# A change to a kernel

A Trainium2 kernel in raw Bass. Each change is traced through the code before it is run; then its result is given, and at the end why.

## The inputs

From the reference program:

~~~python
D_MODEL = 1024
BATCH = 1
SEQ = 256
DEPTH = 2
GRID_W = 64
CTX_LEN = 256
HEADS_A = 4
HD_A = 64
VD_A = 2 * HD_A
WIDTH_A = HEADS_A * VD_A
HEADS_B = 4
KV_HEADS_B = 2
REP_B = HEADS_B // KV_HEADS_B
HD_B = 64
WIDTH_B = HEADS_B * HD_B
WINDOW = 128
BLOCK = 128
CONV_CH = 256
CONV_K = 31
MIX_WIDTH = WIDTH_A + WIDTH_B + CONV_CH
SEG_QA = HEADS_A * 2 * HD_A
SEG_KA = HEADS_A * 2 * HD_A
SEG_VA = HEADS_A * VD_A
SEG_QB = HEADS_B * HD_B
SEG_KB = KV_HEADS_B * HD_B
SEG_VB = KV_HEADS_B * HD_B
SEG_UC = 2 * CONV_CH
IN_WIDTH = SEG_QA + SEG_KA + SEG_VA + SEG_QB + SEG_KB + SEG_VB + SEG_UC
SPLIT_POINTS = (SEG_QA,
                SEG_QA + SEG_KA,
                SEG_QA + SEG_KA + SEG_VA,
                SEG_QA + SEG_KA + SEG_VA + SEG_QB,
                SEG_QA + SEG_KA + SEG_VA + SEG_QB + SEG_KB,
                SEG_QA + SEG_KA + SEG_VA + SEG_QB + SEG_KB + SEG_VB)
N_EXPERTS = 16
N_GROUPS = 4
EXPERTS_PER_GROUP = N_EXPERTS // N_GROUPS
TOP_K = 2
def setup_inputs(seed: int = 0) -> dict:
    key = jax.random.key(seed)
    ks = jax.random.split(key, 24)
    D = D_MODEL
    def nrm(k, shape, s):
        return jax.random.normal(k, shape, jnp.float32) * s
    return {
        'x': nrm(ks[0], (BATCH, SEQ, D), 1.0),
        'c': nrm(ks[1], (BATCH, D), 1.0),
        'ctx': nrm(ks[2], (BATCH, CTX_LEN, D), 1.0),
        'c_ctx': nrm(ks[3], (D,), 1.0),
        'w_ada': nrm(ks[4], (DEPTH, D, 6 * D), 0.5 * D ** -0.5),
        'b_ada': nrm(ks[5], (DEPTH, 6 * D), 0.02),
        'g_mix': 1.0 + nrm(ks[6], (DEPTH, D), 0.05),
        'w_in': nrm(ks[7], (DEPTH, D, IN_WIDTH), D ** -0.5),
        'diff_lambda': nrm(ks[8], (DEPTH, 4, HD_A), 0.1),
        'diff_norm_g': 1.0 + nrm(ks[9], (DEPTH, VD_A), 0.05),
        'attn_sink': nrm(ks[10], (DEPTH, HEADS_B), 0.5),
        'conv_w': nrm(ks[11], (DEPTH, CONV_K, CONV_CH), CONV_K ** -0.5),
        'conv_b': nrm(ks[12], (DEPTH, CONV_CH), 0.02),
        'conv_ln_g': 1.0 + nrm(ks[13], (DEPTH, CONV_CH), 0.05),
        'conv_ln_b': nrm(ks[14], (DEPTH, CONV_CH), 0.02),
        'w_out': nrm(ks[15], (DEPTH, MIX_WIDTH, D), MIX_WIDTH ** -0.5),
        'g_ffn': 1.0 + nrm(ks[16], (DEPTH, D), 0.05),
        'router_w': nrm(ks[17], (D, N_EXPERTS), D ** -0.5),
        'router_bias': nrm(ks[18], (N_EXPERTS,), 0.01),
        'w1': nrm(ks[19], (DEPTH, N_EXPERTS, D, EXPERT_FF), D ** -0.5),
        'w3': nrm(ks[20], (DEPTH, N_EXPERTS, D, EXPERT_FF), D ** -0.5),
        'w2': nrm(ks[21], (DEPTH, N_EXPERTS, EXPERT_FF, D), EXPERT_FF ** -0.5),
        'g_final': 1.0 + nrm(ks[22], (D,), 0.05),
    }
def setup_inputs(seed=0):
    import zlib
    import numpy as np
    out = dict(_drawn_inputs(seed))
    spreads = {}
    factors = {'diff_lambda': 2.881,
     'attn_sink': 25.563,
     'conv_b': 6.345,
     'conv_ln_g': 3.389,
     'conv_ln_b': 8.0,
     'diff_norm_g': 3.422}
    for name, (base, spread) in spreads.items():
        noise = np.random.default_rng([zlib.crc32(name.encode()), seed]).standard_normal(out[name].shape)
        drawn = base * np.exp(spread * noise) if base else spread * noise
        out[name] = jnp.asarray(drawn.astype(out[name].dtype))
    for name, factor in factors.items():
        out[name] = (out[name] * factor).astype(out[name].dtype)
    return out
~~~

## The kernel

This version passes the check below. Parts that the changes do not touch are left out, as marked.

~~~python
import itertools
import math
from contextlib import ExitStack
import concourse.bass as bass
import numpy as np
from concourse import mybir
P = 128
D = 1024
KD = D // P
S_LAT = 256
S_CTX = 256
TOK = S_LAT + S_CTX
# ... lines 13 to 26 left out
NW = D // NG
# ... lines 28 to 35 left out
CHUNK = 512
QUADS = 6 * D // CHUNK // 4
OUT_N = D // CHUNK
# ... lines 39 to 70 left out
def constants(inputs):
# ... lines 72 to 85 left out
        cos, sin = np.cos(ang), np.sin(ang)
        c[:, C_ROPE + t * 128:C_ROPE + t * 128 + 64] = np.stack([cos, cos], 2).reshape(P, 64)
        c[:, C_ROPE + t * 128 + 64:C_ROPE + t * 128 + 128] = np.stack([-sin, sin], 2).reshape(P, 64)
        k = np.arange(S_LAT)
        c[:, C_MASK + t * 256:C_MASK + (t + 1) * 256] = np.where(np.abs(q[:, None] - k) <= WINDOW, 0.0, -BIG * HD ** 0.5)
    c[:, C_I16:C_I16 + 16] = np.arange(16)
    c[:, C_I4:C_I4 + 4] = np.arange(4)
    c[:, C_TOK:C_TOK + TILES] = r[:, None] + P * np.arange(TILES)
    c[:, C_SLOT:C_SLOT + P] = r % SLOT
    c[:, C_COL:C_COL + CB] = np.arange(CB)
    e = np.arange(E_N)
# ... lines 97 to 102 stand in the diff
    def put(key, banks=range(8), bank=None):
        if bank is None:
            name = tuple(banks)
            bank = name[turn.get(name, 0) % len(name)]
# ... lines 107 to 122 stand in the diff
            if prev:
                put(("inT", l) + prev)
            prev = job if is_staged(job) else None
            if quad_after(l, job):
                put(("ada",) + quad_after(l, job))
            if job in SUMS_AFTER:
                put((SUMS_AFTER[job], l))
        if prev:
            put(("inT", l) + prev)
        for step in attention_steps(l):
            if step[0] == "S":
                for m in range(2):
                    put(("S", l, step[1], m), bank=2 * (step[1] % 2) + m)
            elif step[0] == "T":
                put(("T", l, step[1]), (4, 5))
            elif step[0] == "O":
                put(("O", l, step[1]), bank=6)
            elif step[0] == "A":
                if step[2] == 0:
                    put(("ada", 1, step[1]), bank=7)
            elif step[0] == "W":
                if step[3] == 0:
                    put(("wo", l) + step[1:3], bank=7)
            elif step[0] == "C":
                put(("modc", 1), (4, 5))
            else:
                put(("MA", l, step[1]), (4, 5))
                put(("MB", l, step[1]), (4, 5))
        for step in route_steps(l):
            if step[0] == "W":
                put(("wo", l) + step[1:])
            elif step[0] == "T":
                for h in range(2):
                    put(("h2T", l, step[1], h))
            else:
                put(("rt", l, step[1]))
        put(("rk", l))
        put(("tb", l))
# ... lines 161 to 189 left out
def front_units(l):
    out = [("ada", 0, j) for j in range(4)] if l == 0 else [("ada",) + (LATE[0], 4 * LATE[1] + j) for j in range(4)]
    for seg in ("uc", "ka", "b", "va", "qa"):
        out.append((seg,))
        job = [j for j in in_jobs(l) if j[0] == seg][-1]
        if quad_after(l, job):
            la, q = quad_after(l, job)
            out += [("ada", la, 4 * q + j) for j in range(4)]
    if l == 0:
        out += [("ada", 1, 4 * q + j) for q in range(QUADS) if q != LATE[1] for j in range(4)]
# ... lines 200 to 202 left out
def t_jobs(l):
    return [(n, m) for n, (_, u) in enumerate(units_of(l)) for m in range(1 if u < BLK_A else 2)]
def attention_steps(l):
# ... lines 206 to 208 left out
    dense = ([("A", q) for q in range(QUADS) if q != LATE[1]] if l == 0 else []) + [("W", i, h) for i in range(nq - 1) for h in range(OUT_N)]
    heads_out, k = set(), 0
    out = [("S", 0), ("S", 1)]
    def fill(count):
        nonlocal k
        while count and dense and (dense[0][0] == "A" or dense[0][1] in heads_out):
# ... lines 215 to 220 left out
    for n in range(len(units)):
# ... lines 222 to 224 left out
        out += [("T", x) for x, (a, _) in enumerate(tj) if a == n]
        out += [("O", x) for x, (a, _) in enumerate(tj) if a == n - 1]
# ... lines 227 to 231 left out
    out += [("O", x) for x, (a, _) in enumerate(tj) if a == len(units) - 1]
# ... lines 233 to 242 left out
def hybrid_moe_kernel(nc, A):
# ... lines 244 to 247 left out
    with ctx:
# ... lines 249 to 252 left out
        def sems(name, n):
            return [sem(f"{name}_{k}") for k in range(n)]
        ring = sb("ring", [P, RING, KD, CHUNK])
# ... lines 256 to 307 left out
        def mst_of(key):
            l_, q = key
            if l_ == 0:
                return gate[:, 0 if q == 0 else 1, 0:CHUNK]
            return bias12[:, 1] if key == LATE else acc[:, 0 if q == 0 else 1, 0:CHUNK]
# ... lines 313 to 356 left out
        xg = cut(2 * NW)
# ... lines 358 to 369 left out
        UNIT = KD * CHUNK
# ... lines 371 to 376 left out
        ps = ctx.enter_context(nc.psum_tensor("ps", [P, 8, CHUNK], fp32))
# ... lines 378 to 380 left out
        yD = [nc.dram_tensor(f"expert_rows_{l}", [2 * routed(l), D], fp32).ap() for l in range(DEPTH)]
        full = sems("bank_full", 8)
        evict = sems("bank_evicted", 8)
        ring_full = sems("ring_full", RING + EXTRA)
        ring_free = sems("ring_free", RING + EXTRA)
        cst_in = sem("constants_in")
        par_in = sem("parameters_in")
        x_in = sem("x_in")
        c_silu = sem("c_silu")
        setup = sem("setup_done")
        lam_sum = sem("lambda_sums")
        lam_exp = sem("lambda_exps")
        phase = sem("phase")
        c_in = sem("c_in")
        bias_in = sems("bias_in", 2)
        mod_sb = sem("mod_rows_made")
        mod_out = {(l, q): sem(f"mod_rows_stored_{l}_{q}") for l in range(DEPTH) for q in (1, 2)}
        ss_done = sem("squares_summed")
        rs_done = sem("rstd_made")
        y_done = sem("normed")
        ab_done = sem("columns_made")
        pads = sem("pads_zero")
        g_exp = sem("conv_gate_exp")
        cv_d = sem("conv_done")
        ln_d = sem("ln_centred")
        ln_sq = sem("ln_squares")
        ln_v = sem("ln_variance")
        ln_r = sem("ln_rstd")
        ln_n = sem("ln_normed")
        ln_e = sem("ln_exp")
        nm_done = sems("negmax", DEPTH)
        pr_done = sems("probs", DEPTH)
        o_ss = sems("head_squares", DEPTH)
        o_rs = sems("head_rstd", DEPTH)
        o_done = sems("heads_normed", DEPTH)
        gate_in = sems("gate_in", DEPTH)
        gate2_in = sem("ffn_gate_in")
        bc_in = sems("ffn_rows_in", DEPTH)
        bc_done = sems("ffn_scale_made", DEPTH)
        x_add = sems("residual_added", DEPTH)
        ss2 = sems("squares2", DEPTH)
        rs2 = sems("rstd2", DEPTH)
        h2_done = sems("h2_made", DEPTH)
        h2_out = sems("h2_stored", DEPTH)
        m_done = sem("choices_made")
        pl_done = sem("slots_made")
        oh_done = sems("slot_choices_made", DEPTH)
        nb_ready = sem("counts_ready")
        gath = [sems(f"tokens_gathered_{l}", 2) for l in range(DEPTH)]
        xs_rdy = sems("tokens_copied", DEPTH)
        xt_full = sems("xT_product", DEPTH)
        xt_rdy = sems("xT_copied", DEPTH)
        gt_full = sems("gT_product", DEPTH)
        gt_rdy = sems("gT_copied", DEPTH)
        w13_full = sems("w13_product", DEPTH)
        si_rdy = sems("silu_made", DEPTH)
        g_rdy = sems("hidden_made", DEPTH)
        w2_full = sems("w2_product", DEPTH)
        y_rdy = sems("y_copied", DEPTH)
        scat = [sems(f"y_scattered_{l}", 2) for l in range(DEPTH)]
        dve_passed = sem("dve_waits_passed")
        y_in = sems("y_in", TILES)
        comb = sems("y_added", DEPTH)
        pool_chain = sem("pool_chain")
        gidx_set = sems("gather_rows_set", DEPTH)
        sidx_set = sems("scatter_rows_set", DEPTH)
# ... lines 447 to 461 left out
            b, u = PLAN[key]
            e.wait_ge(full[b], u + 1)
        def taken(ins, key):
            ins.then_inc(evict[PLAN[key][0]], 1)
        def wait_taken(e, key):
            b, u = PLAN[key]
            e.wait_ge(evict[b], u + 1)
        def barrier(e, n):
            e.drain().then_inc(phase, 1)
            e.wait_ge(phase, 4 * n)
        def hold(e, semaphore, value, passed):
# ... lines 473 to 479 stand in the diff
        MODS = [(l, q) for l in range(DEPTH) for q in range(QUADS) if (l, q) != LATE] + [LATE]
        def bias_of(n):
            return bias0 if n == 0 else bias12[:, n % 2] if n < QUADS else G[:, 1, 0:CHUNK] if MODS[n] != LATE else bias12[:, 0]
        IN_COL = {"qa": 0, "ka": 1, "va": 2, "b": 3, "uc": 4}
        FRONT, EXPERTS = ring_plan()
        extra = [HT[:].rearrange("p k t -> p (k t)"), area[:, U7_AT:U7_AT + UNIT]]
        def unit_of_slot(x):
            return ring[:, x] if x < RING else extra[x - RING].rearrange("p (k n) -> p k n", k=KD)
        def unit_of_ada(x):
            return ring[:, x].rearrange("p k n -> p (k n)").rearrange("p (k n) -> p k n", k=2)
        def w2_of_slot(x):
# ... lines 491 to 503 left out
        def expert_uses(l, e, x, turn=0):
            return EXPERTS[l][1][x] + e // GROUPS + turn
        def pieces(x):
            return 2 if x == RING + EXTRA - 1 else 1
        def landed(l, e, x, turn=0):
            return 16 * pieces(x) * (expert_uses(l, e, x, turn) + 1)
# ... lines 510 to 516 left out
        w_ada_v = A["w_ada"].rearrange("l (k p) n -> l p k n", p=P)
        w_in_v = A["w_in"].rearrange("l (k p) n -> l p k n", p=P)
        w_out_v = A["w_out"].rearrange("l (k p) n -> l p k n", p=P)
        w13_v = [A[w].rearrange("l e (p k) n -> l e p k n", p=P) for w in ("w1", "w3")]
        w2_v = A["w2"].rearrange("l e (a p k) n -> l e p a k n", p=P, a=2)
        block = ctx.enter_context(nc.Block())
        @block.sync
        def _(sp):
            def load(l, n, src):
                if use(l, n):
                    sp.wait_ge(ring_free[slot(l, n)], use(l, n))
                dst = unit_of_ada(slot(l, n)) if n[0] == "ada" else ring[:, slot(l, n)]
                sp.dma_start(dst, src).then_inc(ring_full[slot(l, n)], 16)
            sp.dma_start(X[:, 0:2], A["x"].rearrange("b (t p) d -> p (b t) d", p=P)).then_inc(x_in, 16)
            sp.dma_start(X[:, 2:4], A["ctx"].rearrange("b (t p) d -> p (b t) d", p=P)).then_inc(x_in, 16)
            for l in range(DEPTH):
                for name in front_units(l):
                    if l and name == ("ada", l, 4 * LATE[1] + 3):
                        sp.wait_ge(y_in[1], 16 * l)
                    if name[0] == "ada":
                        q, j = divmod(name[2], 4)
                        src = w_ada_v[name[1], :, 2 * j:2 * j + 2, q * 4 * CHUNK:(q + 1) * 4 * CHUNK]
                    elif name[0] == "out":
                        src = w_out_v[l, :, :, name[1] * CHUNK:(name[1] + 1) * CHUNK]
                    else:
                        src = w_in_v[l, :, :, IN_COL[name[0]] * CHUNK:(IN_COL[name[0]] + 1) * CHUNK]
                    load(l, name, src)
                def load_expert(e, turn, at_e):
                    for w, x in enumerate(expert_slots(l, e)):
                        if isinstance(turn, int) and e == 1 and w == 0 and l == 0:
                            sp.wait_ge(h2_done[l], routed(l) // P)
                        if isinstance(turn, int) and e == 2 and w == 0:
                            sp.wait_ge(x_add[l], routed(l) // P)
                        if isinstance(turn, int) and e == 2 and w == (1 if l < DEPTH - 1 else 2):
                            sp.wait_ge(phase, 4 * bar(l, 4))
                            sp.wait_ge(h2_out[l], 16 * (routed(l) // P))
                            sp.wait_ge(gath[l][0], 16)
                        n = expert_uses(l, e, x, turn)
                        if not (isinstance(turn, int) and e < 2):
                            y, ey = (expert_slots(l, e - 1)[w + 1], e - 1) if w < 2 else (expert_slots(l, e)[0], e)
                            hold(sp, ring_full[y], landed(l, ey, y, turn), sp_passed)
# ... lines 558 to 572 left out
                for cnd in range(routed(l) // S_LAT):
                    sp.dma_start(gate[:, cnd], modD[l, cnd:cnd + 1, 5 * D:6 * D].broadcast_to([P, D])).then_inc(gate2_in, 16)
        @block.gpsimd
        def _(pool):
            g = nc.gpsimd
            chain = [0]
            def link(ins):
                chain[0] += 1
                ins.then_inc(pool_chain, 1)
                pool.wait_ge(pool_chain, chain[0])
            g.memset(half[:], -0.5)
            g.memset(SC[:], 0.0)
            pool.drain().then_inc(setup, 1)
            def rsqrt(out, s_, m_, n):
                link(g.tensor_scalar(m_, s_, 1.0 / n, EPS, ALU.mult, ALU.add))
                return g.tensor_tensor(out, m_, half[:].to_broadcast(list(out.shape)), ALU.pow)
            def pass_barrier(n):
                pool.sem_inc(phase, 1)
                pool.wait_ge(phase, 4 * n)
            def load_bias(n):
                l_, q = MODS[n]
                for j in range(4):
                    col = (4 * q + j) * CHUNK
                    pool.dma_start(bias_of(n)[32 * j:32 * j + 32, :],
                                   A["b_ada"][l_:l_ + 1, col:col + CHUNK].broadcast_to([32, CHUNK])).then_inc(bias_in[n % 2], 16)
            def store_mod(n):
                l_, q = MODS[n]
                for j in range(4):
                    col = (4 * q + j) * CHUNK
                    pool.dma_start(modD[l_, :, col:col + CHUNK], mst_of(MODS[n])[32 * j:32 * j + 2, :]).then_inc(mod_out[MODS[n]], 16)
            def load_ffn_rows(l):
                if l == 0:
                    x = EXPERTS[l][0][1][0]
                    pool.wait_ge(ring_free[x], EXPERTS[l][1][x])
                for cnd in range(2 if l == 0 else 1):
                    for v in range(2):
                        pool.dma_start(ffn_rows(l, cnd)[:, v], modD[l, cnd:cnd + 1, (3 + v) * D:(4 + v) * D].broadcast_to([P, D])).then_inc(bc_in[l], 16)
                pool.dma_start(ffn_gain(l), A["g_ffn"][l:l + 1, :].broadcast_to([P, D])).then_inc(bc_in[l], 16)
            for l in range(DEPTH):
                nq = TILES if l == 0 else 2
                conds = 2 if l == 0 else 1
                if l == 0:
                    load_bias(0)
                if l == 0:
# ... lines 617 to 623 stand in the diff
                    load_bias(1)
                    load_bias(2)
                    for n in range(1, QUADS):
                        pool.wait_ge(mod_sb, n + 1)
                        store_mod(n)
                else:
                    pool.wait_ge(mod_sb, MODS.index(LATE) + 1)
                    store_mod(MODS.index(LATE))
                    pool.wait_ge(mod_out[LATE], 64)
                pass_barrier(bar(l, 2))
                for q in range(1, QUADS):
# ... lines 635 to 637 left out
                for cnd in range(conds):
                    pool.dma_start(gate[:, cnd], modD[l, cnd:cnd + 1, 2 * D:3 * D].broadcast_to([P, D])).then_inc(gate_in[l], 16)
                if l == 0:
                    pool.wait_ge(mod_sb, QUADS + 1)
                    load_bias(QUADS + 1)
                else:
                    load_ffn_rows(l)
                for i in range(nq):
                    if l == 0 and i == 1:
                        pool.wait_ge(mod_sb, QUADS + 2)
                        store_mod(QUADS + 1)
                        pool.wait_ge(ab_done, 2)
                        pool.wait_ge(mod_out[1, 2], 64)
# ... lines 651 to 661 stand in the diff
                h2_rows = h2D[l].rearrange("t (q n) -> (t q) n", q=NG)
                y_rows = yD[l].rearrange("t (q n) -> (t q) n", q=NG)
                def gather(n, r, made_=0):
                    if not isinstance(n, int) or n >= 2:
                        hold(pool, xs_rdy[l], n - 1, pool_passed)
                    at_ = gidx[r]
                    if isinstance(n, int) and n < PEEL:
                        at_ = TG[:, n:n + 1]
                    else:
                        g.tensor_copy(at_, TG[:, bass.ds(n, 1)]).then_inc(gidx_set[l], 1)
                        hold(pool, gidx_set[l], made_ + 1, pool_passed)
                    pool.indirect_dma_start(xg[:, r * NW:(r + 1) * NW], None, h2_rows, bass.IndirectOffsetOnAxis(ap=at_, axis=0),
# ... lines 674 to 699 left out
                pass_barrier(bar(l, 5))
                if l + 1 == LATE[0]:
                    load_bias(MODS.index(LATE))
                if l == DEPTH - 1:
                    pool.dma_start(GFIN, A["g_final"].rearrange("(a n) -> a n", a=1).broadcast_to([P, D])).then_inc(fin_g, 16)
# ... lines 705 to 707 left out
                if l == DEPTH - 1:
                    barrier(pool, bar(l, 6))
        @block.scalar
        def _(act):
            s = nc.scalar
            act.dma_start(CR[0:8, :], A["c"].rearrange("b (r n) -> (b r) n", n=P)).then_inc(c_in, 16)
            act.dma_start(CR[8:16, :], A["c_ctx"].rearrange("(r n) -> r n", n=P)).then_inc(c_in, 16)
            act.dma_start(cst[:], A["cst"]).then_inc(cst_in, 16)
            act.dma_start(rows_in, A["rows"]).then_inc(par_in, 16)
            act.wait_ge(c_in, 32)
            s.activation(CRS[0:16, :], CR[0:16, :], ACT.Silu).then_inc(c_silu, 1)
            for l in range(DEPTH):
                nq = TILES if l == 0 else 2
                n_ln = TOK if l == 0 else S_LAT
                if l == 0:
                    act.wait_ge(x_in, 32)
                    for t in range(TILES):
                        s.activation(YS[:, t], X[:, t], ACT.Square, accum_out=ss[:, t:t + 1]).then_inc(ss_done, 1)
# ... lines 726 to 732 stand in the diff
                    for a in range(2):
# ... lines 734 to 740 stand in the diff
                    if k >= 2:
                        wait_made(act, ("inT", l) + staged[k - 2])
                def copy_T(job):
                    seg, t = job
                    key = ("inT", l) + job
                    wait_made(act, key)
                    src = bank(key).rearrange("p (b t) -> p b t", b=4)
                    cols = slice(t * P, (t + 1) * P)
                    if seg == "b":
                        if t < 2 or l == 0:
                            s.activation(qT[:, 4:6, cols], src[:, 0:2], ACT.Identity)
# ... lines 752 to 796 left out
                barrier(act, bar(l, 2))
                units, tj = units_of(l), t_jobs(l)
                def exps(n):
# ... lines 800 to 803 left out
                    prior = [k for k, (a, _) in enumerate(tj) if a == n - 2]
# ... lines 805 to 829 left out
                    taken(s.activation(HT[:, 0:4, cols], bank(("MA", l, i)).rearrange("p (b t) -> p b t", b=4), ACT.Identity,
                                       scale=NC[:, l, 4:5]), ("MA", l, i))
                    wait_made(act, ("MB", l, i))
                    taken(s.activation(HT[:, 4:6, cols], bank(("MB", l, i))[:, 0:256].rearrange("p (b t) -> p b t", b=2), ACT.Identity), ("MB", l, i))
                exps(0)
                exps(1)
                for st_ in attention_steps(l):
                    if st_[0] == "T":
                        copy_aT(st_[1])
                        n, m = tj[st_[1]]
                        if n + 2 < len(units) and m == (0 if units[n][1] < BLK_A else 1):
# ... lines 841 to 847 stand in the diff
                def store_h2(i):
                    act.wait_ge(h2_done[l], i + 1)
                    act.dma_start(h2D[l].rearrange("(t p) d -> t p d", p=P)[i], H2[:, i]).then_inc(h2_out[l], 16)
                def columns(i):
                    if i >= 2:
                        wait_made(act, ("rt", l, i - 2))
                    for h in range(2):
                        key = ("h2T", l, i, h)
                        wait_made(act, key)
                        taken(s.activation(hTr[:, i % 2, 4 * h:4 * h + 4], bank(key).rearrange("p (b t) -> p b t", b=4), ACT.Identity), key)
                def logits(i):
# ... lines 859 to 875 left out
                barrier(act, bar(l, 4))
# ... lines 877 to 881 left out
                barrier(act, bar(l, 5))
# ... lines 883 to 888 left out
                if l == DEPTH - 1:
                    for i in range(2):
                        act.wait_ge(fin_o, i + 1)
                        act.dma_start(A["out"].rearrange("b (t p) d -> p (b t) d", p=P)[:, i], X[:, i]).then_inc(stored, 16)
                    act.wait_ge(stored, 32)
                    barrier(act, bar(l, 6))
        @block.vector
        def _(dve):
# ... lines 897 to 900 left out
            def parameters():
                wait_made(dve, ("par",))
                taken(v.tensor_copy(PC[:].rearrange("p l a -> p (l a)"), bank(("par",))[:, 0:DEPTH * 15]), ("par",))
                wait_made(dve, ("cw",))
                taken(v.tensor_copy(CW[:].rearrange("p c k -> p (c k)"), bank(("cw",))[:, 0:2 * DEPTH * KCONV]), ("cw",))
                dve.wait_ge(par_in, 16)
                v.tensor_tensor(DLP, DL[:, :, 0::2], DL[:, :, 1::2], ALU.mult)
                v.tensor_scalar(nsink[:], sink[:], -1.0, None, ALU.mult)
                dve.drain()
                for l in range(DEPTH):
                    v.tensor_scalar(NC[:, l, 0:4], PC[:, l, 11:15], -1.0, None, ALU.mult)
                    v.tensor_scalar(NC[:, l, 4:5], PC[:, l, 8:9], 1.0 - lambda_init(l), None, ALU.mult)
                v.tensor_reduce(lamx[:], DLP, AX.X, ALU.add).then_inc(lam_sum, 1)
                dve.wait_ge(lam_exp, 1)
                for l in range(DEPTH):
                    v.scalar_tensor_tensor(neglam[:, l:l + 1], lamx[:, l, 1:2], -lambda_init(l), lamx[:, l, 0:1], ALU.add, ALU.subtract)
            def mod_rows(key):
                n = MODS.index(key)
                wait_made(dve, ("ada",) + key)
                dve.wait_ge(bias_in[n % 2], 64 * (n // 2 + 1))
                if key == (0, 2):
                    dve.wait_ge(mod_out[0, 1], 64)
                taken(v.tensor_tensor(mst_of(key), bank(("ada",) + key), bias_of(n), ALU.add), ("ada",) + key)
                dve.drain().then_inc(mod_sb, 1)
            def mod_columns(l):
                key = ("modc", l)
                wait_made(dve, key)
                cols = bank(key).rearrange("p (b j r) -> p b j r", b=4, j=4)
                for cnd in range(2):
                    dst = [AB[:, l, cnd, w].rearrange("p (j b) -> p b j", b=4) for w in range(2)]
                    v.tensor_copy(dst[0], cols[:, :, 0:2, cnd])
                    last = v.scalar_tensor_tensor(dst[1], cols[:, :, 2:4, cnd], 1.0, PC[:, l, 0:8].rearrange("p (j b) -> p b j", b=4), ALU.add, ALU.mult)
                taken(last, key)
                dve.drain().then_inc(ab_done, 1)
            for l in range(DEPTH):
                nq = TILES if l == 0 else 2
                conds = nq // 2
                n_ln = TOK if l == 0 else S_LAT
                n_seq = conds
                for t in range(TILES):
                    dve.wait_ge(rs_done, TILES * l + t + 1)
                    v.tensor_scalar(YS[:, t], X[:, t], rstd[:, t:t + 1], None, ALU.mult).then_inc(y_done, 1)
                if l == 0:
# ... lines 944 to 950 stand in the diff
                    for a in range(2):
                        last = v.tensor_scalar(HT[:, kk + a, cnd * 256:cnd * 256 + 256], bank(key)[:, a * 256:a * 256 + 256],
                                               AB[:, l, cnd, 1, kk + a:kk + a + 1], AB[:, l, cnd, 0, kk + a:kk + a + 1], ALU.mult, ALU.add)
# ... lines 954 to 960 stand in the diff
                        for c2 in range(2):
                            src = zpad[:, c2, 0:n_seq, k:k + S_LAT]
                            dst = acc[:, c2, 0:n_ln].rearrange("p (s t) -> p s t", s=n_seq)
                            w = CW[:, c2, l * KCONV + k:l * KCONV + k + 1]
                            if k == 0:
                                v.tensor_scalar(dst, src, w, PC[:, l, 9 + c2:10 + c2], ALU.mult, ALU.add)
                            else:
                                v.scalar_tensor_tensor(dst, src, w, dst, ALU.mult, ALU.add)
                            if c2 == 1:
                                dve.drain()
                            yield
# ... lines 972 to 975 left out
                def rope(job, n_heads, outs):
# ... lines 977 to 981 left out
                    x_ = bank(key)[:, 0:w]
                    v.tensor_tensor(RT[:, 0, 0:w].rearrange("p (h d) -> p h d", d=64), x_.rearrange("p (h d) -> p h d", d=64), cosv, ALU.mult)
                    xs = x_.rearrange("p (h a f) -> p h a f", a=4, f=16)
# ... lines 985 to 1063 left out
                barrier(dve, bar(l, 2))
# ... lines 1065 to 1112 left out
                def add_half(i, h):
# ... lines 1114 to 1117 left out
                    cols = slice(h * CHUNK, (h + 1) * CHUNK)
# ... lines 1119 to 1124 left out
                def take_dense(step):
                    if step[0] == "A":
# ... lines 1127 to 1132 left out
                for st_ in attention_steps(l):
# ... lines 1134 to 1141 left out
                    elif st_[0] == "O":
                        take_o(st_[1])
                    elif st_[0] == "C":
                        mod_columns(1)
                    elif st_[0] == "M":
                        head_norm(st_[1])
                    elif st_[0] in ("A", "W") and st_[-1] == KD - 1:
                        if ended:
                            take_dense(ended)
                        ended = st_
                take_dense(ended)
# ... lines 1153 to 1159 stand in the diff
                    rows = H2[:, i].rearrange("t (k p) -> t p k", k=KD)
                    v.scalar_tensor_tensor(hn[:, i % 2], X[:, i], rstd[:, i:i + 1], ffn_rows(l, cnd)[:, 1], ALU.mult, ALU.mult)
                    dve.drain()
                    v.tensor_tensor(rows, hn[:, i % 2].rearrange("t (p k) -> t p k", k=KD), ffn_rows(l, cnd)[:, 0].rearrange("t (p k) -> t p k", k=KD), ALU.add).then_inc(h2_done[l], 1)
                for i in range(nq - 1):
                    make_h2(i)
                for h in range(OUT_N):
                    add_half(nq - 1, h)
                make_h2(nq - 1)
                def T3(x_):
                    return x_[:, 0:nq]
                def over(x_, n):
                    return x_[:, 0:nq].unsqueeze(2).to_broadcast([P, nq, n])
# ... lines 1173 to 1200 left out
                def by_group(x_):
                    return T3(x_).rearrange("p t (g e) -> p t e g", e=4)
                def along(x_, axis):
                    return T3(x_).unsqueeze(axis).to_broadcast([P, nq, 4, 4])
# ... lines 1205 to 1288 left out
                barrier(dve, bar(l, 4))
# ... lines 1290 to 1295 left out
                def copy_x(n):
# ... lines 1297 to 1303 left out
                    v.tensor_copy(xs, xg[:, bass.ds(at_, NW)]).then_inc(xs_rdy[l], 1)
# ... lines 1305 to 1336 left out
                barrier(dve, bar(l, 5))
# ... lines 1338 to 1350 left out
                if l == DEPTH - 1:
                    barrier(dve, bar(l, 6))
        @block.tensor
        def _(pe):
# ... lines 1355 to 1360 left out
            def parameters():
                pe.wait_ge(par_in, 16)
                made(t_.transpose(bank(("par",))[:, 0:DEPTH * 15], PR[0:DEPTH * 15, :], ident[0:DEPTH * 15, 0:DEPTH * 15]), ("par",))
                nk = DEPTH * KCONV
                for c2 in range(2):
                    last = t_.transpose(bank(("cw",))[:, c2 * nk:(c2 + 1) * nk], CWR[0:nk, c2 * P:(c2 + 1) * P], ident[0:nk, 0:nk])
                made(last, ("cw",))
            def mod_columns(l):
                key = ("modc", l)
# ... lines 1370 to 1374 left out
            def ada_part(l, q, k):
                key = ("ada", l, q)
                row = l if (l, q) == LATE else 0
                x = slot(row, ("ada", l, 4 * q + k // 2))
                if k == 0:
                    claim(pe, key)
                if k % 2 == 0:
                    arrived(pe, row, ("ada", l, 4 * q + k // 2))
                for c in range(4):
                    last = mm(bank(key)[32 * c:32 * c + 32, :], SC[:, k], unit_of_ada(x)[:, k % 2, c * CHUNK:(c + 1) * CHUNK], k == 0, k == KD - 1)
                if k == KD - 1:
                    made(last, key)
                    pe.drain().then_inc(ring_free[x], 1)
                elif k % 2:
                    last.then_inc(ring_free[x], 1)
            def ada(l, q):
                for k in range(KD):
                    ada_part(l, q, k)
            for l in range(DEPTH):
                nq = TILES if l == 0 else 2
# ... lines 1395 to 1404 stand in the diff
                        mod_columns(0)
                    key = ("nT", l, q)
                    claim(pe, key)
                    cnd, kk = q // 4, 2 * (q % 4)
                    for a in range(2):
                        for t in range(2):
# ... lines 1411 to 1417 stand in the diff
                    claim(pe, key)
                    stg = ST[:, staged.index(job) % 2]
                    for b in range(2 if job[0] == "b" and job[1] >= 2 and l else 0, 4):
                        last = t_.transpose(bank(key)[:, b * P:(b + 1) * P], stg[:, b * P:(b + 1) * P], ident)
                    made(last, key)
                def channel_sums(name):
                    if name == "mu":
                        pe.wait_ge(cv_d, l + 1)
                    else:
                        pe.wait_ge(ln_sq, l + 1)
                    src = acc if name == "mu" else G
# ... lines 1429 to 1433 left out
                prev, jobs = None, in_jobs(l)
                for x_, job in enumerate(jobs):
                    seg, t = job
                    key = ("in", l) + job
                    unit = ring[:, slot(l, (seg,))]
                    if x_ == 0 or jobs[x_ - 1][0] != seg:
                        arrived(pe, l, (seg,))
                    claim(pe, key)
                    if by_column(job):
                        for b in range(2):
                            cols = slice((2 * (t - S_LAT // P) + b) * P, (2 * (t - S_LAT // P) + b + 1) * P)
# ... lines 1445 to 1450 stand in the diff
                            last = mm(bank(key)[:, 256:512], HT[:, k, t * P:(t + 1) * P], unit[:, k, 256:512], k == 0, k == KD - 1)
                        else:
                            last = mm(bank(key), HT[:, k, t * P:(t + 1) * P], unit[:, k], k == 0, k == KD - 1)
                    made(last, key)
                    if x_ == len(jobs) - 1 or jobs[x_ + 1][0] != seg:
                        pe.drain().then_inc(ring_free[slot(l, (seg,))], 1)
                    if prev:
                        transposes(prev)
                    prev = job if job in staged else None
                    if quad_after(l, job):
                        ada(*quad_after(l, job))
# ... lines 1462 to 1465 left out
                barrier(pe, bar(l, 2))
# ... lines 1467 to 1477 left out
                for st_ in attention_steps(l):
                    what, x_ = st_[0], st_[1] if len(st_) > 1 else None
                    if what == "A":
# ... lines 1481 to 1485 left out
                    elif what == "S":
                        i, u = units[x_]
                        k0 = 0 if i < 2 else S_LAT
                        for m in range(2):
                            claim(pe, ("S", l, x_, m))
                        masked = u >= BLK_A and i < 2
                        for m in range(2):
                            rows = slice(64 * m, 64 * m + 64)
                            last = mm(bank(("S", l, x_, m))[:, 0:TOK - k0], qT[rows, u, i * P:(i + 1) * P], kT[rows, u, k0:TOK], True, not masked)
                            if not masked:
                                made(last, ("S", l, x_, m))
                        if masked:
                            o = (1 - i) * P
                            for m in range(2):
                                made(mm(bank(("S", l, x_, m))[:, o:o + P], ident, cst[:, C_MASK + i * 256 + o:C_MASK + i * 256 + o + P], False, True), ("S", l, x_, m))
                    elif what == "T":
                        n, m = tj[x_]
                        i, u = units[n]
                        key = ("T", l, x_)
# ... lines 1505 to 1509 left out
                    elif what == "O":
                        n, m = tj[x_]
                        i, u = units[n]
                        key = ("O", l, x_)
                        wait_taken(pe, ("T", l, x_))
                        claim(pe, key)
                        c0, w = (u * P, P) if u < BLK_A else (512 + (u - BLK_A) * HD, HD)
                        nkt = 4 if i < 2 else 2
                        for kt in range(nkt):
                            last = mm(bank(key)[:, 0:w], aT[:, x_ % 2, kt * P:(kt + 1) * P], V[:, 4 - nkt + kt, c0:c0 + w], kt == 0, kt == nkt - 1)
                        made(last, key)
                    else:
                        pe.wait_ge(o_done[l], x_ + 1)
                        for name, b0, b1 in (("MA", 0, 4), ("MB", 4, 6)):
                            key = (name, l, x_)
                            claim(pe, key)
# ... lines 1526 to 1532 stand in the diff
                        key = ("h2T", l, i, h)
                        claim(pe, key)
                        for b in range(4):
                            k = 4 * h + b
                            last = t_.transpose(bank(key)[:, b * P:(b + 1) * P], H2[:, i, k * P:(k + 1) * P], ident)
                        made(last, key)
                def logits(i):
                    for h in range(2):
                        wait_taken(pe, ("h2T", l, i, h))
                    key = ("rt", l, i)
# ... lines 1543 to 1569 left out
                barrier(pe, bar(l, 4))
# ... lines 1571 to 1617 left out
                def expert(e, turn, at_e, first=False):
                    sl, before = expert_slots(l, e), expert_slots(l, e - 1)
                    waits = [landed(l, e, x, turn) for x in sl[:2]]
                    free = []
                    if not first:
                        waits.append(landed(l, e - 1, before[2], turn))
                        free = [before[0], before[1]]
                        if not (isinstance(turn, int) and e < 2):
# ... lines 1626 to 1630 left out
                    with pe.If(blocks > 1):
                        hold(pe, ring_full[sl[2]], landed(l, e, sl[2], turn), pe_passed)
# ... lines 1633 to 1647 left out
                barrier(pe, bar(l, 5))
                if l == DEPTH - 1:
                    barrier(pe, bar(l, 6))
_NAMES = ["x", "c", "ctx", "c_ctx", "w_ada", "b_ada", "w_in", "w_out", "g_ffn", "w1", "w3", "w2", "g_final"]
def kernel(**inputs):
# ... lines 1653 to 1655 left out
    arrays, A = {}, {}
    for name in _NAMES:
        a = np.ascontiguousarray(inputs[name])
        arrays[f"in_{name}"] = a
        A[name] = nc.dram_tensor(f"in_{name}", a.shape, mybir.dt.from_np(a.dtype), kind="ExternalInput").ap()
    arrays["in_cst"] = constants(inputs)
    arrays["in_rows"] = parameter_rows(inputs)
    A["rows"] = nc.dram_tensor("in_rows", arrays["in_rows"].shape, mybir.dt.float32, kind="ExternalInput").ap()
    A["cst"] = nc.dram_tensor("in_cst", arrays["in_cst"].shape, mybir.dt.float32, kind="ExternalInput").ap()
    A["out"] = nc.dram_tensor("out", (1, S_LAT, D), mybir.dt.float32, kind="ExternalOutput").ap()
    hybrid_moe_kernel(nc, A)
    return run_bass_kernel_spmd(nc, [arrays], core_ids=[0]).results[0]["out"]
~~~

## The check

Each version is built for the chip and then run in the instruction-level simulator with its race detector on. The run must end, and the outputs must be finite and agree with the reference within bounds. A version can fail by a data race, a semaphore race, a deadlock, NaN or inf, wrong values, a read of memory that it has not written, or a refusal by the build. The simulator fills memory that was never written with NaN and refuses most reads of bytes that still belong to an earlier tile.

## Change 1, to the kernel above

~~~diff
--- before.py
+++ after.py
@@ -97,6 +97,7 @@
     c[:, C_LT:C_LT + E_N * E_N] = (e[None, :] < e[:, None]).reshape(-1)
     c[:, C_Q] = NG * NO_ROW + r // SLOT
     return c
+COLUMNS = (0, 4, 1, 5, 2, 6, 3, 7)
 SUMS_AFTER = {("va", 0): "mu", ("va", 2): "var"}
 def bank_plan():
     uses, plan, turn = [0] * 8, {}, {}
@@ -107,16 +108,17 @@
             turn[name] = turn.get(name, 0) + 1
         plan[key] = (bank, uses[bank])
         uses[bank] += 1
-    put(("c",))
+    put(("c",), bank=0)
     for l in range(DEPTH):
         nq = TILES if l == 0 else 2
         if l == LATE[0]:
             put(("ada",) + LATE, bank=7)
-        for g in range(8):
-            if l == 0 and g == 4:
-                for key in (("par",), ("cw",), ("ada", 0, 0), ("modc", 0)):
-                    put(key)
-            put(("nT", l, g), range(8 if l == 0 else 7))
+        for j, q in enumerate(COLUMNS):
+            if l == 0 and j == 4:
+                for b, key in enumerate((("par",), ("cw",), ("ada", 0, 0), ("modc", 0))):
+                    put(key, bank=4 + b)
+            put(("nT", l, q), bank=j % (8 if l == 0 else 7))
+        turn[tuple(range(8))] = l
         prev = None
         for job in in_jobs(l):
             put(("in", l) + job)
@@ -473,7 +475,7 @@
             e.wait_ge(semaphore, value)
             e.sem_inc(passed, 1)
         def bar(l, k):
-            return 5 * l + k
+            return 3 * l + {2: 1, 4: 2, 5: 3, 6: 4}[k]
         ident = cst[:, C_ID:C_ID + P]
         tri = cst[:, C_TRI:C_TRI + P]
         ones = cst[:, C_ONE:C_ONE + P]
@@ -617,7 +619,6 @@
                     for i in range(TILES):
                         pool.wait_ge(ss_done, i + 1)
                         rsqrt(rstd[:, i:i + 1], ss[:, i:i + 1], ms[:, i:i + 1], D).then_inc(rs_done, 1)
-                barrier(pool, bar(l, 1))
                 g.memset(zpad[:, :, :, 0:PADC], 0.0)
                 g.memset(zpad[:, :, :, PADC + S_LAT:], 0.0).then_inc(pads, 1)
                 if l == 0:
@@ -651,11 +652,11 @@
                         load_ffn_rows(l)
                     pool.wait_ge(o_ss[l], i + 1)
                     rsqrt(rs4[:, i % 2], ss4[:, i % 2], ms4[:, i % 2], 2 * HD).then_inc(o_rs[l], 1)
-                barrier(pool, bar(l, 3))
-                link(g.memset(xg[:], 0.0))
                 for i in range(nq):
                     pool.wait_ge(ss2[l], i + 1)
                     rsqrt(rstd[:, i:i + 1], ss[:, i:i + 1], ms[:, i:i + 1], D).then_inc(rs2[l], 1)
+                    if i == 0:
+                        link(g.memset(xg[:], 0.0))
                 pass_barrier(bar(l, 4))
                 pool.wait_ge(pl_done, l + 1)
                 pool.wait_ge(h2_out[l], 16 * nq)
@@ -726,7 +727,7 @@
                     act.wait_ge(lam_sum, 1)
                     s.activation(lamx[:], lamx[:], ACT.Exp).then_inc(lam_exp, 1)
                 act.wait_ge(ab_done, l + 1)
-                for q in range(1, 8, 2):
+                for q in range(4, 8):
                     key = ("nT", l, q)
                     wait_made(act, key)
                     cnd, kk = q // 4, 2 * (q % 4)
@@ -734,7 +735,6 @@
                         last = s.activation(HT[:, kk + a, cnd * 256:cnd * 256 + 256], bank(key)[:, a * 256:a * 256 + 256], ACT.Identity,
                                             bias=AB[:, l, cnd, 0, kk + a:kk + a + 1], scale=AB[:, l, cnd, 1, kk + a:kk + a + 1])
                     taken(last, key)
-                barrier(act, bar(l, 1))
                 staged = [j for j in in_jobs(l) if is_staged(j)]
                 def st_free(job):
                     k = staged.index(job)
@@ -841,7 +841,6 @@
                             exps(n + 2)
                     elif st_[0] == "M":
                         mixed(st_[1])
-                barrier(act, bar(l, 3))
                 def second(i):
                     act.wait_ge(x_add[l], i + 1)
                     s.activation(H2[:, i], X[:, i], ACT.Square, accum_out=ss[:, i:i + 1]).then_inc(ss2[l], 1)
@@ -944,7 +943,7 @@
                     parameters()
                     mod_rows((0, 0))
                     mod_columns(0)
-                for q in range(0, 8, 2):
+                for q in range(4):
                     key = ("nT", l, q)
                     wait_made(dve, key)
                     cnd, kk = q // 4, 2 * (q % 4)
@@ -954,7 +953,6 @@
                     taken(last, key)
                 if l == LATE[0]:
                     mod_rows(LATE)
-                barrier(dve, bar(l, 1))
                 staged = [j for j in in_jobs(l) if is_staged(j)]
                 def conv_taps():
                     for k in range(KCONV):
@@ -1153,7 +1151,6 @@
                 dve.wait_ge(bc_in[l], 16 * (2 * conds + 1))
                 for cnd in range(conds):
                     v.scalar_tensor_tensor(ffn_rows(l, cnd)[:, 1], ffn_rows(l, cnd)[:, 1], 1.0, ffn_gain(l), ALU.add, ALU.mult)
-                barrier(dve, bar(l, 3))
                 def make_h2(i):
                     cnd = i // 2
                     dve.wait_ge(rs2[l], i + 1)
@@ -1395,10 +1392,10 @@
                 n_ln = TOK if l == 0 else S_LAT
                 if l == LATE[0]:
                     ada(*LATE)
-                for q in range(8):
-                    if q % 4 == 0:
+                for j, q in enumerate(COLUMNS):
+                    if j < 2:
                         pe.wait_ge(y_done, TILES * l + 2 + q // 2)
-                    if l == 0 and q == 4:
+                    if l == 0 and j == 4:
                         parameters()
                         wait_taken(pe, ("c",))
                         ada(0, 0)
@@ -1411,7 +1408,6 @@
                             last = t_.transpose(bank(key)[:, a * 256 + t * P:a * 256 + (t + 1) * P],
                                                 YS[:, 2 * cnd + t, (kk + a) * P:(kk + a + 1) * P], ident)
                     made(last, key)
-                barrier(pe, bar(l, 1))
                 def transposes(job):
                     key = ("inT", l) + job
                     wait_taken(pe, ("in", l) + job)
@@ -1445,6 +1441,9 @@
                             for k in range(KD):
                                 last = mm(bank(key)[:, b * S_CTX:(b + 1) * S_CTX], unit[:, k, cols], HT[:, k, S_LAT:TOK], k == 0, k == KD - 1)
                     for k in range(KD if not by_column(job) else 0):
+                        if x_ == 0 and k % 2 == 0:
+                            wait_taken(pe, ("nT", l, k // 2))
+                            wait_taken(pe, ("nT", l, 4 + k // 2))
                         if seg == "uc":
                             last = mm(bank(key)[:, 0:n_ln], unit[:, k, t * P:(t + 1) * P], HT[:, k, 0:n_ln], k == 0, k == KD - 1)
                         elif seg == "b" and l and t >= 2:
@@ -1526,7 +1525,6 @@
                             for b in range(b0, b1):
                                 last = t_.transpose(bank(key)[:, (b - b0) * P:(b - b0 + 1) * P], O[x_ % 2][:, b * P:(b + 1) * P], ident)
                             made(last, key)
-                barrier(pe, bar(l, 3))
                 def columns(i):
                     pe.wait_ge(h2_done[l], i + 1)
                     for h in range(2):
~~~

### Trace

1. Hunks in order.
- `COLUMNS = (0, 4, 1, 5, 2, 6, 3, 7)` is new.
- `bank_plan` fixes the banks for `c`, `par`, `cw`, `ada 0 0`, `modc 0` and all `nT` keys, then sets `turn[tuple(range(8))] = l`.
- `bar` renumbers the barriers on `phase`.
- Pool loses barrier 1, ahead of the `zpad` memsets and `load_bias(1)`, `load_bias(2)`.
- Pool loses barrier 3, and `memset(xg)` moves behind the first `rs2` step.
- ACT takes `nT` 4..7 and loses barriers 1 and 3.
- DVE takes `nT` 0..3 and loses barriers 1 and 3.
- PE walks `COLUMNS`, with the `y_done` waits at j<2 and the parameters at j==4, and loses barriers 1 and 3.
- The first `in` job on PE gains `wait_taken` on the `nT` keys.

2. Bank plan, layer 0. `c` is bank 0, use 0. The keys at j=0..3 (q=0,4,1,5) get banks 0..3. At j==4, `par`, `cw`, `ada 0 0` and `modc 0` get banks 4, 5, 6, 7. Then q=2,6,3,7 get banks 4..7, use 1. PE issues c, nT 0,4,1,5, par, cw, ada, modc, nT 2,6,3,7, which is the order of the plan. Bank 0's `nT 0` claims after `c` is taken. With `turn` = 0 the next ring key lands on bank 0, last used by `nT 0`.

3. Layer 1: `ada LATE` is in bank 7. `bank=j % 7` gives 0..6, then 0 again for q=7. `turn` = 1 makes the next key bank 1. `nT 7` at bank 0 waits until `nT 0` is taken by DVE, which needs only `nT 0` made and the columns ready. DVE does q=0..3 and ACT q=4..7, each ascending. PE emits 0,4,1,5,2,6,3,7, so each consumer's order agrees with PE's. No cycle appears.

4. Does the layer-0 parameter step hang? DVE runs `parameters()`, `mod_rows((0, 0))`, `mod_columns(0)` before its `nT` copies. PE needs banks 4..7 for these, all unused. `nT 2` at bank 4 then needs `par` taken, which DVE does first. ACT waits `ab_done >= 1`, supplied by `mod_columns(0)`. Every wait has a source that does not depend on it.

5. `y_done` waits: j=0, q=0 gives 4l+2, enough for YS tiles 0 and 1. j=1, q=4 gives 4l+4, all four tiles. Later q values need no more.

6. HT reads: does the first projection see finished columns? At x_==0, k=0 waits for `nT` 0 and 4, whose kk=0 covers HT rows 0 and 1. k=2 waits for 1 and 5; k=6 waits for 3 and 7. Odd k is covered by the pair. The loop is empty for a by-column job, but `front_units` puts `uc` first and that job has its own branch in this loop. All eight keys are therefore waited on before later jobs.

7. Barrier numbers: layer 0 gives 1, 2, 3; layer 1 gives 4, 5, 6, with the last at 7. Four engines add one each, and each wait is `4 * n`. No engine can add for n+1 before passing n. Consistent; SP's `4 * bar(l, 4)` follows the function.

8. Removed barrier 1 on Pool. The layer-0 order is now `load_bias(0)`; four times `wait_ge(ss_done, i+1)` with `rsqrt`; the two `zpad` memsets; `load_bias(1)`; `load_bias(2)`. Which waits went? Barrier 1 held Pool until DVE had arrived, and DVE arrived after `mod_rows((0, 0))`. What depended on that?

9. `load_bias(n)` issues four DMAs with `.then_inc(bias_in[n % 2], 16)`. For n=0 this adds 64 to `bias_in[0]`. For n=2 it adds 64 to the same semaphore. `mod_rows((0, 0))` has n=0 and executes `dve.wait_ge(bias_in[n % 2], 64 * (n // 2 + 1))`, that is `bias_in[0] >= 64`. Before the change, barrier 1 put the increments of `load_bias(2)` after this wait. Is there another order now?

10. Candidates between `load_bias(0)` and `load_bias(2)`: `ss_done` comes from ACT squares, which need only `x_in`. The `link` waits are on Pool's own `pool_chain`. `rs_done` is only produced by Pool. No line waits on `bias_in[0]`, `mod_sb`, `ab_done` or an eviction. DVE's wait lies behind `y_done` work, `parameters()` with its `par_in` and `lam_exp` waits, and `wait_made` of `ada 0 0`, which needs four `w_ada` units. So DVE can reach its wait with up to eight DMAs in flight or landed on `bias_in[0]`.

11. Does sharing the Pool queue order the increments? The Trainium skill's DMA page says that two DMAs in flight sharing one semaphore can let a wait pass before the first has fully landed, because early engine completions of the later one fill the count. Each bias DMA posts 16 single increments from engines that finish independently. A value of 64 can thus contain increments of `load_bias(2)` while some of `bias0` is missing. The wait is no longer tied to its four DMAs: a semaphore race, with a possible early read of `bias0` behind it.

12. Do the other bias slots share this? `load_bias(1)` is the first on `bias_in[1]`. `load_bias(QUADS + 1)`, n=4 on `bias_in[0]`, comes after `mod_sb >= QUADS + 1`, so after DVE passed the waits for n=0 and n=2. The LATE load follows barrier 5. Only the pair 0 and 2 lost its separation. In memory `bias0` and `bias12[:, 0]` have different names; their placement is left out.

13. `zpad` memset: Pool may now run it while PE still reads YS or PE and DVE read the parameter rows. Whether `zpad` or `bias12` overlays any of these stands in left-out lines.

14. Removed barrier 3. Pool's `memset(xg)` now follows `ss2 >= 1`. ACT's `second(0)` stands after all its attention steps, and the last `mixed` waits for `MA` and `MB`, which PE makes after the last `O` step. So aT, V and O reads precede it. Still live are, among others, the last tile's `W` products on HT and the ring, and DVE's `add_half` and its scaling of `ffn_rows`. The address of `xg` within `cut` is not printed. ACT's H2 write is in the same position.

15. Forecast: steps 2 to 7 close, and steps 13 and 14 stay open on unprinted addresses. Step 11 is present on every schedule as a missing order, early in layer 0, before the later overlaps. The likely first failure is the race detector reporting `bias_in[0]`. The remaining doubt is whether the detector credits the common Pool queue with an order of increments.

Verdict before the run: it fails with a semaphore race (chance of passing: 22 in 100).

### Result

The version failed with a semaphore race.

~~~text
SemaphoreRace: DVE (I-1772) waits for semaphore $143 bias_in_0 >= 64, which can be met by Pool (I-422) (incremented it to 16), Pool (I-423) (incremented it to 32), Pool (I-424) (incremented it to 48), Pool (I-425) (incremented it to 64) and also by Pool (I-448) (incremented it to 80), Pool (I-449) (incremented it to 96), Pool (I-450) (incremented it to 112), Pool (I-451) (incremented it to 128): on hardware the wait may pass after either.
~~~

## Trying a fix

Step 11 found this fault: I-422 to I-425 are `load_bias(0)` and I-448 to I-451 `load_bias(2)`, all on `bias_in_0`, awaited for 64. The repair ties Pool to DVE's `mod_sb` of 1. Barrier 3 likewise drained DVE between scaling `ffn_rows` and `make_h2`; that drain returns too.

~~~diff
--- before.py
+++ after.py
@@ -620,4 +620,5 @@
                         pool.wait_ge(ss_done, i + 1)
                         rsqrt(rstd[:, i:i + 1], ss[:, i:i + 1], ms[:, i:i + 1], D).then_inc(rs_done, 1)
+                pool.wait_ge(mod_sb, 1)
                 g.memset(zpad[:, :, :, 0:PADC], 0.0)
                 g.memset(zpad[:, :, :, PADC + S_LAT:], 0.0).then_inc(pads, 1)
@@ -1152,4 +1153,5 @@
                 for cnd in range(conds):
                     v.scalar_tensor_tensor(ffn_rows(l, cnd)[:, 1], ffn_rows(l, cnd)[:, 1], 1.0, ffn_gain(l), ALU.add, ALU.mult)
+                dve.drain()
                 def make_h2(i):
                     cnd = i // 2
~~~

The first `mod_sb` increment follows DVE's wait for 64, so `load_bias(2)` can no longer fill it. DVE needs only `load_bias(0)` and `rs_done` from Pool before that, so no cycle arises; in layer 1 the wait already holds. The drain orders the `ffn_rows` write before its read. The main risk is a data race hidden behind the first message: `zpad`, `xg` or H2 may share bytes whose placement is left out. Chance of passing: 57 in 100.

The patched version passed the check.

The run confirms that the `mod_sb` wait removes the semaphore race; the patched version was not run on a chip. The wait cures it but orders more than needed: it also holds the `zpad` memsets and `load_bias(1)`, giving up their overlap, while a place directly before `load_bias(2)` would be enough for this semaphore race. That placement was not run, and whether the `zpad` memsets or `load_bias(1)` need the wait for their bytes turns on left-out lines. The forecast's "only" omits `SC`, which Pool clears and `ada(0, 0)` reads. The added `dve.drain()` was not tested alone.

## Why change 1 failed

An increment outside a wait's count is safe if it is ordered after the wait, or after the increments that the wait counts. The Trainium skill's DMA page says that a DMA's 16 increments come from engines that finish independently, so a shared queue gives neither order. `barrier(pool, bar(l, 1))` had supplied the first. A chip is exposed too: DVE could add `bias0` before all of it has landed. How often is not run.

The trace in hindsight. The forecast was right. Step 9 decided it, with step 10 showing no intervening wait and step 11 supplying the rule. Step 10 is wrong that the ACT squares need only `x_in`: `act.wait_ge(c_in, 32)` stands before them in ACT's program. That wait does not order Pool after DVE's wait either, so the conclusion stands. Step 14 left out that `barrier(dve, bar(l, 3))` also held DVE's drain between the writes of `ffn_rows(l, cnd)[:, 1]` and their reads in `make_h2`. The `rs2` wait there does not cover those writes. The patched version puts a drain back, and no run shows the `mod_sb` wait without it, so whether the check would report its absence is open.

Step 12's claim that only n=0 and n=2 lost their separation rests partly on the load of n=3, which is not printed. Step 6 takes the first job from `front_units`, since `in_jobs` is left out; step 14's order of the last `M` step is also unprinted. The message settles step 15's doubt: the detector gives these increments no order from the common Pool queue.

The detector reported no overlap of the kind left open in steps 13 and 14 in the patched version. For step 13 that says less about the failing version, because the patch also holds the `zpad` memsets and the bias loads behind `mod_rows((0, 0))`.

To carry over. When a barrier between two DMA groups that increment one semaphore is removed, check that the increments of the second are still ordered after the wait for the first group, or after the increments which that wait counts. Sharing an issuing queue does not supply that order.
